# A change to a kernel

A Trainium2 kernel in raw Bass. Each change is traced through the code before it is run; then its result is given, and at the end why.

## The inputs

From the reference program:

~~~python
D_MODEL = 1024
BATCH = 1
SEQ = 256
DEPTH = 2
N_MEM = 256
RMS_EPS = 1e-6
MAX_POS_OFFSET = 1024
MASK_VALUE = -1e30
SSM_GROUPS = 32
SSM_GROUP_CH = 16
SSM_WIDTH = SSM_GROUPS * SSM_GROUP_CH
SSM_STATE = 64
MLA_HEADS = 8
MLA_Q_RANK = 512
MLA_KV_RANK = 256
MLA_NOPE = 64
MLA_ROPE = 32
MLA_V = 64
MLA_WIDTH = MLA_HEADS * MLA_V
ROPE_THETA = 10000.0
Q_BLOCK = 128
HG_HEADS = 4
HG_DK = 128
HG_DV = 128
HG_WIDTH = HG_HEADS * HG_DK
HG_CHUNK = 64
X_HEADS = 4
X_HEAD_DIM = 128
X_WIDTH = X_HEADS * X_HEAD_DIM
D_FF = -(-(8 * D_MODEL) // (3 * 256)) * 256
N_BRANCH = 3
IN_SPLITS = [SSM_WIDTH, MLA_Q_RANK, MLA_KV_RANK, MLA_ROPE,
             HG_HEADS * HG_DK, HG_HEADS * HG_DK, HG_HEADS * HG_DV, HG_HEADS * HG_DV,
             N_BRANCH * D_MODEL]
D_IN = sum(IN_SPLITS)
HEAD_DIM = 64
SWA_Q_HEADS = 8
SWA_KV_HEADS = 2
WINDOW = 128
BLOCK = 128
DIFF_HEADS = 4
DIFF_QK_DIM = 64
DIFF_V_DIM = 2 * DIFF_QK_DIM
D_FF_2 = ((8 * D_MODEL // 3 + 127) // 128) * 128
EPS = 1e-6
def setup_inputs(seed=0):
    out = dict(first_inputs(seed))
    for name, value in second_inputs(seed + 1).items():
        if name != "x":
            out[name + "_2"] = value
    return out
def setup_inputs(seed=0):
    import zlib
    import numpy as np
    out = dict(_drawn_inputs(seed))
    spreads = {}
    factors = {'ssm_lam_re': 8.0,
     'ssm_lam_im': 2.754,
     'ssm_b_re': 3.882,
     'ssm_b_im': 3.739,
     'ssm_c_re': 3.892,
     'ssm_c_im': 3.839,
     'ssm_log_step': 2.934,
     'mla_q_norm': 6.066,
     'norm_cross': 5.526,
     'norm_mem': 2.714,
     'qn_a_2': 8.0,
     'kn_a_2': 8.0,
     'sink_2': 8.0,
     'qn_b_2': 5.236,
     'kn_b_2': 5.571,
     'lk2_2': 3.676,
     'subln_2': 3.592,
     'g_ffn_2': 3.082,
     'conv_b_2': 4.446}
    for name, (base, spread) in spreads.items():
        noise = np.random.default_rng([zlib.crc32(name.encode()), seed]).standard_normal(out[name].shape)
        drawn = base * np.exp(spread * noise) if base else spread * noise
        out[name] = __import__('jax').numpy.asarray(drawn.astype(out[name].dtype))
    for name, factor in factors.items():
        out[name] = (out[name] * factor).astype(out[name].dtype)
    return out
~~~

## The kernel

This version passes the check below. Parts that the changes do not touch are left out, as marked.

~~~python
import itertools
from contextlib import ExitStack
import numpy as np
import concourse.bass as bass
from concourse import mybir
ALU = mybir.AluOpType
ACT = mybir.ActivationFunctionType
F32 = mybir.dt.float32
F32R = mybir.dt.float32r
I32 = mybir.dt.int32
U8 = mybir.dt.uint8
AX_X = mybir.AxisListType.X
P = 128
S = 256
TT = S // P
DM = 1024
KT = DM // P
# ... lines 18 to 23 left out
HEADS = 8
# ... lines 25 to 37 left out
RSLOTS = 4
HSLOTS = 3
# ... lines 40 to 42 left out
def build(nc, T, out):
    with ExitStack() as ctx:
# ... lines 45 to 52 left out
        XN = sb("XN", [P, TT, DM])
        HTH = nc.alloc_sbuf_tensor_at("HTH", [P, KT, S], F32R, offset=ht_at)
        HTF = nc.alloc_sbuf_tensor_at("HTF", [P, KT, S], F32, offset=ht_at)
        HTL = nc.alloc_sbuf_tensor_at("HTL", [P, KT, S], F32R, offset=htl_at)
        HTLF = nc.alloc_sbuf_tensor_at("HTLF", [P, KT, S], F32, offset=htl_at)
        A = sb("A", [P, 6144])
# ... lines 59 to 67 left out
        OT = nc.alloc_sbuf_tensor_at("OT", [P, 8, S], F32, offset=ot_at)
        OTR = nc.alloc_sbuf_tensor_at("OTR", [P, 8, S], F32R, offset=ot_at)
# ... lines 70 to 72 left out
        W = sb("W", [P, RSLOTS, WCOLS])
        WH = sb("WH", [P, HSLOTS, WCOLS], F32R)
        WL = sb("WL", [P, HSLOTS, WCOLS], F32R)
        IDENT = sb("IDENT", [P, P])
# ... lines 77 to 118 left out
        sem = Sems()
        flat = lambda t: t[:, :, :].rearrange("p a b -> p (a b)")
        aff = A[:, 0:FT * S].rearrange("p (f t) -> p f t", t=S)
        gates = A[:, :].rearrange("p (t n) -> p t n", t=TT)
# ... lines 123 to 147 left out
        merged = XN
        oHG = (OTR[:, 0:4, :], OTR[:, 4:8, :])
# ... lines 150 to 152 left out
        oML = OT[:, 4:8, :]
# ... lines 154 to 170 left out
        for name, rows in R1_ROWS:
# ... lines 172 to 181 left out
        bank_order = [(0, 0), (1, 0), (0, 1), (1, 1)]
# ... lines 183 to 205 left out
        split_before = {}
        chunk_before = {}
# ... lines 208 to 210 left out
        def ahead(name):
            upto = split_before[name]
            while (upto < len(splits) and upto < split_before[name] + AHEAD
                   and splits[upto][0] < chunk_before[name] + RSLOTS):
                upto += 1
            return upto
        def wait_full(eng, name, split_to=None):
            b, n = group[name]
            if split_to:
                split_to(ahead(name))
            eng.wait_ge(sem[f"bank_full{b}"], n)
        def bank(name):
            return banks[group[name][0]]
# ... lines 224 to 226 left out
        all_maps = [(tag, l, h) for l in range(DEPTH) for tag, n in (("mla", HEADS), ("cross", XH)) for h in range(n)]
        all_maps += [("a2", l, i) for l in range(DEPTH) for i in range(SWQ + 2 * DFH)]
        map_at = {m: n + 1 for n, m in enumerate(all_maps)}
        with_probs = [m for m in all_maps if m[0] != "a2" or m[2] >= SWQ and m[2] % 2 == 1]
        probs_at = {m: n + 1 for n, m in enumerate(with_probs)}
# ... lines 232 to 247 left out
        def _(pe):
# ... lines 249 to 252 left out
            def begin(*name):
                while done["n"] % BANKS in unfinished:
                    done["n"] += 1
                b = done["n"] % BANKS
                done["n"] += 1
                use = uses[b] = uses.get(b, 0) + 1
                unfinished.add(b)
                assert name not in group, name
                group[name] = (b, use)
                if use > 1:
                    pe.wait_ge(sem[f"bank_free{b}"], use - 1)
                return banks[b]
            def end(ins, *name):
                split_before[name] = len(splits)
                chunk_before[name] = len(chunks)
                unfinished.discard(group[name][0])
                ins.then_inc(sem[f"bank_full{group[name][0]}"], 1)
            def freed(*name):
                wait_freed(pe, name)
            def chunk(name, srcs, k, cols, low="dve"):
                n = len(chunks)
                chunks.append((name, srcs, k, cols))
                if low is None:
                    pe.wait_ge(sem[f"w_full{n % RSLOTS}"], raw_full(n))
                    return n, W[:, n % RSLOTS, 0:k * cols].rearrange("p (k n) -> p k n", k=k)
                m = len(splits)
                splits.append((n, low))
                split_of[n] = m
                s, v = low_done(m)
                pe.wait_ge(sem[s], v)
                chunk_release[n] = (s, v)
                return n, [w[:, m % HSLOTS, 0:k * cols].rearrange("p (k n) -> p k n", k=k) for w in (WH, WL)]
# ... lines 285 to 289 left out
            def release_with(n, gname):
                released(n, f"bank_full{group[gname][0]}", group[gname][1])
            def release(n, ins):
                s = f"w_used{n % RSLOTS}"
                open_at[s] = open_at.get(s, 0) + 1
                ins.then_inc(sem[s], 1)
                released(n, s, open_at[s])
            def rows(name, l, k0, k, c0, cols):
                w = T[name][l]
                return [w[k0 * P:(k0 + k) * P, c0:c0 + cols].rearrange("(k p) n -> p k n", p=P)]
            def product(out, a, b, at_a, at_b, start, stop):
                if not isinstance(a, (list, tuple)):
                    return pe.matmul(out, at_a(a), at_b(b), start=start, stop=stop, skip_group_check=True)
                for i, (x, y) in enumerate(((0, 0), (0, 1), (1, 0))):
                    m = pe.matmul(out, at_a(a[x]), at_b(b[y]), start=(start and i == 0), stop=(stop and i == 2),
                                  skip_group_check=True)
                return m
# ... lines 307 to 309 left out
            def token_steps(tag, wname, l, act, K, c0, cols, low="dve", kstep=2, halves=None):
                ps = [begin(*tag, tt) for tt in range(TT)]
                for k0 in range(0, K, kstep):
                    src, slot = act, lambda k: k
                    if halves and k0 // kstep % 2:
                        n, w = chunk(tag, rows(wname, l, k0, kstep, c0, cols), kstep, cols, "both")
                        src, slot = halves, half_slot
                    else:
                        n, w = chunk(tag, rows(wname, l, k0, kstep, c0, cols), kstep, cols, low)
                    need_rows(act, k0 + kstep)
                    for tt in range(TT):
                        for k in range(kstep):
                            m = product(ps[tt][:, 0:cols], src, w,
                                        lambda a: a[:, slot(k0 + k), tt * P:tt * P + P], lambda b: b[:, k, :],
                                        k0 + k == 0, k0 + k == K - 1)
                        if k0 + kstep == K:
                            end(m, *tag, tt)
                    if k0 + kstep == K:
                        release_with(n, (*tag, TT - 1))
                    else:
                        release(n, m)
                    yield
# ... lines 332 to 340 stand in the diff
                        for h in range(2):
                            m = product(ps[tt, h][:, :], act, w,
                                        lambda a: a[:, at + k, tt * P:tt * P + P],
                                        lambda b: b[:, 0, h * 512:h * 512 + 512], k == 0, k == K - 1)
                            if k == K - 1:
                                end(m, *tag, tt, h)
                    if k == K - 1:
                        release_with(n, (*tag, 1, 1))
# ... lines 349 to 363 stand in the diff
                            chunk_seen(k)
                            ready(k)
                        m = product(ps[tt, h][:, :], act, ws[k][1], lambda a: a[:, slot(k), tt * P:tt * P + P],
                                    lambda b: b[:, 0, h * 512:h * 512 + 512], k == 0, k == K - 1)
                        if (tt, h) == bank_order[-1] and k == K - 2:
                            release(ws[k][0], m)
                    end(m, *tag, tt, h)
                release_with(ws[K - 1][0], (*tag, *bank_order[-1]))
                yield
            def raw_T(n, j, tag):
                for tt in range(TT) if tag else ():
                    freed(*tag, tt, j // 2)
                ps = begin("hT", n, j)
                for k in range(2):
                    for tt in range(TT):
                        m = pe.transpose(ps[:, k * S + tt * P:k * S + tt * P + P],
                                         X[:, tt, (2 * j + k) * P:(2 * j + k) * P + P], IDENT[:, :])
                end(m, "hT", n, j)
            def token_row(n):
                pe.wait_ge(sem["rstd"], n + 1)
                ps = begin("rb", n)
                for tt in range(TT):
# ... lines 386 to 405 stand in the diff
            def feature_steps(tag, wname, l, act, K, c0, tiles, low="dve", kstep=2, extra=0):
                cols = tiles * P + extra
                ps = [begin(*tag, j) for j in range((tiles + 1) // 2)]
                if extra:
                    kr = begin(*tag, "kr")
                for k0 in range(0, K, kstep):
                    n, w = chunk(tag, rows(wname, l, k0, kstep, c0, cols), kstep, cols, low)
                    need_rows(act, k0 + kstep)
                    last = k0 + kstep == K
                    for j in range(tiles):
                        for k in range(kstep):
                            m = product(ps[j // 2][:, (j % 2) * S:(j % 2) * S + S], w, act,
                                        lambda a: a[:, k, j * P:j * P + P], lambda b: b[:, k0 + k, :],
                                        k0 + k == 0 and j % 2 == 0, k0 + k == K - 1)
                        if last and (j % 2 == 1 or j == tiles - 1):
                            end(m, *tag, j // 2)
                    if extra:
                        for tt in range(TT):
                            for k in range(kstep):
                                m = product(kr[:, tt * extra:(tt + 1) * extra], act, w,
                                            lambda a: a[:, k0 + k, tt * P:tt * P + P],
                                            lambda b: b[:, k, tiles * P:cols],
                                            k0 + k == 0 and tt == 0, k0 + k == K - 1)
                        if last:
                            end(m, *tag, "kr")
                    if last:
                        release_with(n, (*tag, "kr" if extra else (tiles - 1) // 2))
                    else:
                        release(n, m)
                    yield
            def norm_T(n, rows=XN):
                for j in range(KT // 2):
# ... lines 438 to 440 left out
                    ps = begin("hT", n, j)
                    for k in range(2):
                        for tt in range(TT):
                            m = pe.transpose(ps[:, k * S + tt * P:k * S + tt * P + P],
                                             rows[:, tt, (2 * j + k) * P:(2 * j + k) * P + P], IDENT[:, :])
                    end(m, "hT", n, j)
# ... lines 447 to 449 left out
            def need_rows(act, k):
                while any(act is t for t in (HT, *whole.values())) and fresh and k > fresh[0][1]:
                    freed(*fresh.pop(0)[0])
            HT = (HTH, HTL)
            def scores(tag, m, qT, kT):
                ps = begin(tag, "s", m)
# ... lines 456 to 458 left out
                end(ins, tag, "s", m)
            def probs_T(tag, m):
                ps = begin(tag, "t", m)
                for kt in range(TT):
                    for tt in range(TT):
                        ins = pe.transpose(ps[:, kt * S + tt * P:kt * S + tt * P + P],
                                           p_buf(tag, m[1])[:, tt, kt * P:kt * P + P], IDENT[:, :])
                end(ins, tag, "t", m)
            def parameters():
                pe.wait_ge(sem["params"], 16 * N_PARAMS)
                pe.wait_ge(sem["ls_rows"], 1)
                ps = begin("par")
                pe.transpose(ps[:, 0:NR1], R1[0:NR1, :], IDENT[0:NR1, 0:NR1])
                pe.transpose(ps[:, C3:CLS], R3[0:4 * PAIRS + KT, :], IDENT[0:4 * PAIRS + KT, 0:4 * PAIRS + KT])
                m = pe.transpose(ps[:, CLS:CLS + 32], LSB, IDENT[0:32, 0:32])
                end(m, "par")
            pe.wait_ge(sem["mix_rows"], 16)
            pe.wait_ge(sem["consts"], 1)
            ps = begin("par0")
            m = pe.transpose(ps[:, 0:16], R1[0:16, :], IDENT[0:16, 0:16])
            end(m, "par0")
            def ssm_b(l):
                pe.wait_ge(sem["ssm_rows"], 16 * 12 * (l + 1))
                for c in range(2):
                    ps = begin("bT", l, c)
                    for q in range(4):
                        m = pe.transpose(ps[:, q * P:q * P + P], brow[c][:, 4 * q:4 * q + 4, :].rearrange("p a b -> p (a b)"),
                                         IDENT[:, :])
                    end(m, "bT", l, c)
            def ssm_c(l):
                for c in range(2):
                    ps = begin("cT", l, c)
                    for q in range(4):
                        m = pe.transpose(ps[:, q * P:q * P + P], crow[c][:, q, :, :].rearrange("p a b -> p (a b)"),
                                         IDENT[:, :])
                    end(m, "cT", l, c)
            def ssm_in(l, q):
# ... lines 496 to 499 left out
                for j in range(4):
                    ps = begin("bu", l, q, j)
# ... lines 502 to 505 left out
                    end(m, "bu", l, q, j)
            def ssm_out(l, q):
                pe.wait_ge(sem["ct_ready"], 2 * (l + 1))
                pe.wait_ge(sem["states"], 4 * l + q + 1)
                ps = begin("y", l, q)
# ... lines 511 to 514 left out
                end(m, "y", l, q)
# ... lines 516 to 535 left out
            def to_T(tag, src, tiles, wait=None):
                if wait:
                    pe.wait_ge(*wait)
                for j in range((tiles + 1) // 2):
                    ps = begin(*tag, j)
                    for k in range(min(2, tiles - 2 * j)):
                        for tt in range(TT):
                            m = pe.transpose(ps[:, k * S + tt * P:k * S + tt * P + P], src(tt, 2 * j + k), IDENT[:, :])
                    end(m, *tag, j)
            nrm = 0
            for l in range(DEPTH):
# ... lines 547 to 557 left out
                def ssm_u(*qs):
                    src = HTLF
                    ws = {}
                    for half in range(2):
                        for q in qs:
                            if half == 0:
                                begin("u", l, q)
                                cols = T["w_in"][l][:, q * P:q * P + P].rearrange("(k p) n -> p k n", p=P)
# ... lines 566 to 604 left out
                if l == 0:
                    ssm_b(0)
                    pe.wait_ge(sem["params_later"], 16 * N_LATER)
                    ps = begin("par2")
                    for c in range(DEPTH):
                        m = pe.transpose(ps[:, c * NR2:(c + 1) * NR2], R2[c][0:NR2, :], IDENT[0:NR2, 0:NR2])
                    end(m, "par2")
# ... lines 612 to 637 left out
                token_out(("uq", l, 0), "mla_w_uq", l, qlT, 4, 0, 512, low=None)
                latent_sums()
                token_out(("uq", l, 1), "mla_w_uq", l, qlT, 4, 512, 256, low=None)
                if l == 0:
                    ssm_out(l, 2)
                for h in range(2):
                    token_out(("ukv", l, h), "mla_w_ukv", l, kvlT, 2, h * 512, 512, low=None)
# ... lines 645 to 647 left out
                for n in range(2):
                    if l == 0 and n == 1:
                        ssm_out(l, 3)
                    token_out(("gate", l, n), "w_in", l, HTF, KT, 3360 + 512 * n, 512, low=None, halves=mix_half)
                level(l, 0)
                for n in range(2, 6):
                    token_out(("gate", l, n), "w_in", l, HTF, KT, 3360 + 512 * n, 512, low=None, halves=mix_half)
# ... lines 655 to 657 left out
                def glu(h):
                    token_out(("glu", l, h, 1), "ssm_w_glu", l, UT, 4, DM + h * 512, 512, low=None, halves=glu_half)
                    token_out(("glu", l, h, 0), "ssm_w_glu", l, UT, 4, h * 512, 512, low=None, halves=glu_half)
                def mla_in(which, tok):
                    for j in range(HEADS // 2):
                        ps = begin(which, l, j)
                        for k in range(2):
                            for tt in range(TT):
                                m = pe.transpose(ps[0:QD, k * S + tt * P:k * S + tt * P + P],
                                                 tok[:, tt, (2 * j + k) * QD:(2 * j + k) * QD + QD], IDENT[:, :])
                        end(m, which, l, j)
# ... lines 669 to 679 left out
                for tt in range(TT):
                    ps = begin("ho", l, tt)
# ... lines 682 to 687 left out
                    end(m, "ho", l, tt)
                mla_in("qT", qtok)
                glu(1)
                to_T(("hoT", l), lambda tt, h: HV[:, tt, h * P:h * P + P], 4, wait=(sem["ho_ready"], 2 * (l + 1)))
# ... lines 692 to 694 left out
                token_out_wide(("yh", l), "hg_w_o", l, oHG, 4, low="both")
                input_from("hT", nrm)
                nrm += 1
                feature_out(("ck", l), "x_w_kv", l, HT, KT, 0, 4, low="pool")
                token_out(("cv", l), "x_w_kv", l, HT, KT, 512, 512, low="pool")
                def mla_pv(h):
                    freed("mla", "t", (l, h))
                    if h % 2 == 0:
                        begin("mo", l, h // 2)
                    ps = bank(("mo", l, h // 2))
                    for kt in range(TT):
                        m = pe.matmul(ps[64 * (h % 2):64 * (h % 2) + 64, 0:S], vtok[:, kt, h * VD:h * VD + VD],
                                      PT[h % 2][:, kt, :], start=(kt == 0), stop=(kt == TT - 1), skip_group_check=True)
                    if h % 2 == 1:
                        end(m, "mo", l, h // 2)
                for h in range(HEADS + 3):
                    if h < HEADS:
                        freed("qT", l, h // 2)
                        freed("kT", l, h // 2)
                        scores("mla", (l, h), qTm[0:QD, h, :], kTm[0:QD, h, :])
                    if 2 <= h < HEADS + 2:
                        pe.wait_ge(sem["probs"], probs_at["mla", l, h - 2])
# ... lines 717 to 726 stand in the diff
                queries = feature_steps(("cq", l), "x_w_q", l, HT, KT, 0, 4)
                next(queries)
                for j in range(2, 4):
                    raw_T(nrm, j, ("wo", l))
                for _ in queries:
                    pass
                nrm += 1
                for j in range(2):
                    freed("ck", l, j)
                    freed("cq", l, j)
                    freed("cv", l, j)
                for h in range(XH + 3):
                    if h < XH:
                        scores("cross", (l, h), cqT[:, h, :], ckT[:, h, :])
# ... lines 741 to 743 left out
                    if h >= 3:
                        g = h - 3
                        freed("cross", "t", (l, g))
                        ps = begin("co", l, g)
# ... lines 748 to 750 left out
                        end(m, "co", l, g)
                    if h == XH + 1:
                        input_from("co", l, per=1, tiles=XH)
                        output = wide_steps(("xo", l), "x_w_o", l, HT, 4, low="pool", after=nrm, at=4)
# ... lines 755 to 758 left out
                def ffn(tag, wup, wdown, l, n, before, after):
                    input_from("hT", n)
                    for j in range(FT // 2):
# ... lines 762 to 764 left out
                        ps = [begin(tag, l, 2 * j + i) for i in range(2)]
                        for k0 in range(0, KT, 2):
                            srcs = [T[wup][l][k0 * P:(k0 + 2) * P, half * DFF + 2 * j * P:half * DFF + 2 * (j + 1) * P]
                                    .rearrange("(k p) n -> p k n", p=P) for half in range(2)]
                            c, w = chunk((tag, l, j), srcs, 2, 512)
                            need_rows(HT, k0 + 2)
                            for i in range(2):
                                for half in range(2):
                                    for k in range(2):
                                        c0 = half * 256 + i * P
                                        m = product(ps[i][:, half * S:half * S + S], w, HT,
                                                    lambda a: a[:, k, c0:c0 + P], lambda b: b[:, k0 + k, :],
                                                    k0 + k == 0 and half == 0, k0 + k == KT - 1)
                                if k0 + 2 == KT:
                                    end(m, tag, l, 2 * j + i)
                            if k0 + 2 == KT:
                                release_with(c, (tag, l, 2 * j + 1))
                            else:
                                release(c, m)
                            if (j, k0) == (0, 0):
                                raw_T(n, 2, before)
                                raw_T(n, 3, before)
                            if (j, k0) == (0, KT - 2):
                                token_row(n)
                    ps = {(tt, h): begin(tag + "d", l, tt, h) for tt in range(TT) for h in range(2)}
# ... lines 790 to 794 left out
                    for k in range(FT if after is None else FT - 2):
                        c, w = chunk((tag + "d", l), rows(wdown, l, k, 1, 0, DM), 1, DM)
                        seen(k)
                        low_ready(k)
                        for tt in range(TT):
                            for h in range(2):
                                m = product(ps[tt, h][:, :], inner if k < 4 else HT, w,
                                            lambda a: a[:, k % KT, tt * P:tt * P + P],
                                            lambda b: b[:, 0, h * 512:h * 512 + 512], k == 0, k == FT - 1)
                                if k == FT - 1:
                                    end(m, tag + "d", l, tt, h)
                        if k == FT - 1:
                            release_with(c, (tag + "d", l, 1, 1))
                        else:
                            release(c, m)
                    if after is not None:
                        for _ in last_two((tag + "d", l), wdown, l, HT, FT, ps, after, "dve", lambda k: k % KT,
# ... lines 812 to 816 left out
            for l in range(DEPTH):
# ... lines 818 to 822 left out
                def qk_T(unit, js):
                    pe.wait_ge(sem["roped2"], NU * l + unit + 1)
                    for j in js:
                        ps = begin("qk2", l, j)
                        for k in range(2):
                            for tt in range(TT):
                                m = pe.transpose(ps[:, k * S + tt * P:k * S + tt * P + P], srcs[2 * j + k](tt), IDENT[:, :])
                        end(m, "qk2", l, j)
                def proj(j, kstep=2):
                    return token_steps(("p2", l, j), "w_in_2", l, HT2, KT, 512 * j, 512 if j < 4 else 256, low=None,
                                       kstep=kstep)
                def window_scores(h):
                    r = 64 * (h % 2)
                    ps = begin("a2", "s", (l, h))
# ... lines 837 to 960 left out
        def low_parts(eng, who, done, upto):
            for m in range(done[0], min(upto, len(splits))):
                n, low = splits[m]
                if low == who:
                    width = chunks[n][2] * chunks[n][3]
# ... lines 966 to 1037 left out
        def _(pool):
            count = [0]
            def link(ins):
                count[0] += 1
                ins.then_inc(sem["pool_chain"], 1)
                pool.wait_ge(sem["pool_chain"], count[0])
            def signal(ins, name, value):
                ins.then_inc(sem[name], 1)
                pool.wait_ge(sem[name], value)
# ... lines 1047 to 1096 left out
            def both_parts(m):
                n, _ = splits[m]
                width = chunks[n][2] * chunks[n][3]
# ... lines 1100 to 1103 left out
                high, low, raw = WH[:, m % HSLOTS, 0:width], WL[:, m % HSLOTS, 0:width], W[:, n % RSLOTS, 0:width]
# ... lines 1105 to 1107 left out
            def split_to(upto):
                for m in range(lows[0], min(upto, len(splits))):
                    if splits[m][1] == "both":
                        both_parts(m)
                        lows[0] = m + 1
                    else:
                        low_parts(pool, "pool", lows, m + 1)
            def halves_of(dst, src, *ks):
                pair = lambda t, k: t[:, k:k + 2, :].rearrange("p a b -> p (a b)")
                for k in ks:
                    high, low = pair(dst[0], half_slot(k)), pair(dst[1], half_slot(k))
# ... lines 1119 to 1184 left out
        def _(act):
            count = [0]
            def link(ins):
                count[0] += 1
                ins.then_inc(sem["act_chain"], 1)
                act.wait_ge(sem["act_chain"], count[0])
            def signal(ins, name, value):
                ins.then_inc(sem[name], 1)
                act.wait_ge(sem[name], value)
            def free_after(ins, *name):
                b, n = group[name]
                ins.then_inc(sem[f"bank_free{b}"], 1)
                act.wait_ge(sem[f"bank_free{b}"], n)
# ... lines 1198 to 1203 left out
            def split_to(upto):
                for m in range(highs[0], min(upto, len(splits))):
                    n, who = splits[m]
                    if who == "both":
                        continue
                    width = chunks[n][2] * chunks[n][3]
                    act.wait_ge(sem[f"w_full{n % RSLOTS}"], raw_full(n))
                    if m >= HSLOTS:
                        s, v = split_release[m - HSLOTS]
                        act.wait_ge(sem[s], v)
                    signal(copy(WH[:, m % HSLOTS, 0:width], W[:, n % RSLOTS, 0:width]), "high", high_done(m))
                highs[0] = max(highs[0], upto)
            def full(*name):
                wait_full(act, name, split_to)
# ... lines 1218 to 1255 left out
            def norm_rows(n, src, dst=XN):
                split_to(ahead(("hT", n, 0)) - 1)
                act.wait_ge(sem["rstd"], n + 1)
                for h in range(2):
                    cols = slice(512 * h, 512 * h + 512)
# ... lines 1261 to 1273 left out
            def evict(dst, *name, width=512, func=ACT.Copy, scale=1.0, split=True):
                wait_full(act, name, split_to if split else None)
                free_after(act.activation(dst, bank(name)[:, 0:width], func, scale=scale), *name)
# ... lines 1277 to 1324 left out
            def high_of(k, n, *name, at=0, dst=HTH):
                split_to(max(split_before[name], ahead(name) - 1))
                wait_full(act, name)
                highs_done[0] += 1
                signal(copy(dst[:, at + k:at + k + n, :].rearrange("p a b -> p (a b)"), bank(name)[:, 0:n * S]),
                       "in_high", highs_done[0])
# ... lines 1331 to 1381 left out
            for l in range(DEPTH):
# ... lines 1383 to 1416 left out
                def take_hg():
                    for tt in range(TT):
                        evict(HG[:, tt, :], "hg", l, tt, func=ACT.Silu)
                if l == 0:
                    evict(RB, "rb", mix_norm, width=S)
                for q in range(2):
                    tables(l, q)
                if l:
                    evict(RB, "rb", mix_norm, width=S)
# ... lines 1426 to 1429 left out
                if l == 0:
                    ssm_weights(0)
                    evict(PAR[:, C2:C3], "par2", width=DEPTH * NR2)
                    take_bu(l, 0)
                    take_bu(l, 1)
                for j in range(2):
                    evict(two(HK, j), "hf", l, j, func=ACT.Sigmoid)
                for j in range(2):
                    evict(two(HQ, j), "hq", l, j, func=ACT.Silu)
# ... lines 1439 to 1450 left out
                evict(HSSQ[:, 0, 0:4], "lssq", l, width=4)
                act.wait_ge(sem["lat_rstd"], l + 1)
                for part, width in ((0, 512), (1, 256)):
                    for tt in range(TT):
                        evict(qtok[:, tt, part * 512:part * 512 + width], "uq", l, part, tt, width=width,
                              scale=HRSTD[:, 0, tt:tt + 1])
                for half in range(2):
                    for tt in range(TT):
                        name = ("ukv", l, half, tt)
                        full(*name)
# ... lines 1461 to 1464 left out
                        free_after(copy(vt, ps[:, :, NOPE:P], HRSTD[:, 0, 2 + tt:3 + tt]), *name)
                if l == 0:
                    setup_rest()
                def level_exps(i):
                    m = P if i == 8 else LEVELS[i - 1]
                    act.wait_ge(sem["level_diff"], 8 * l + i)
                    if i >= 3:
                        full("lev", l, i - 2, 1)
# ... lines 1473 to 1476 left out
                def gate(n):
                    for tt in range(TT):
                        evict(gates[:, tt, n * 512:n * 512 + 512], "gate", l, n, tt, func=ACT.Sigmoid)
                if l == 1:
                    for tt in range(TT):
                        for h in range(2):
                            full("ffd", l - 1, tt, h)
# ... lines 1484 to 1495 left out
                def glu_gate(h):
                    for tt in range(TT):
                        if 4 * l + 2 * h + tt >= 2:
                            act.wait_ge(sem["glu_used"], 4 * l + 2 * h + tt - 1)
                        evict(PB[:, 1024 + 512 * tt:1536 + 512 * tt], "glu", l, h, 1, tt, func=ACT.Sigmoid)
                def take_T(which, dst):
                    for j in range(HEADS // 2):
                        full(which, l, j)
                        free_after(copy(dst[0:QD, 2 * j:2 * j + 2, :].rearrange("p a b -> p (a b)"),
# ... lines 1505 to 1507 left out
                evict(hA2.rearrange("p a b -> p (a b)"), "lev", l, 8, 0)
                for tt in range(TT):
                    full("ho", l, tt)
# ... lines 1511 to 1514 left out
                act.wait_ge(sem["mem_rows"], 16 * (l + 1))
                norm_sums(nrm, memX, memSq)
                norm_rows(nrm, memX, memX)
                for j in range(2):
                    high_of(2 * j, 2, "hoT", l, j, dst=oHG[0])
                norm_cols(nrm, "norm_mem", l)
                nrm += 1
                for j in range(2):
                    evict(two(ckT, j), "ck", l, j)
                for tt in range(TT):
                    evict(cv[:, tt, :], "cv", l, tt)
                for h in range(HEADS + 3):
                    if h < HEADS:
                        exps("mla", (l, h), h)
# ... lines 1529 to 1535 stand in the diff
                nrm += 1
                for j in range(2):
                    evict(two(cqT, j), "cq", l, j, scale=P ** -0.5)
                for h in range(XH + 3):
                    if h < XH:
                        exps("cross", (l, h), h)
                    if 2 <= h < XH + 2:
                        take_PT("cross", (l, h - 2), h - 2)
                    if h >= 3:
                        high_of(h - 3, 1, "co", l, h - 3, at=4)
                norm_in(nrm, "norm_ffn", l, ("xo", l))
                evict(RB, "rb", nrm, width=S)
                nrm += 1
                for f in range(FT):
                    if (l, f) == (0, 6):
                        ssm_weights(1)
                    split_to(ahead(("ff", l, f)))
# ... lines 1553 to 1557 left out
            split_to(split_before["ffd", DEPTH - 1, 1, 1])
# ... lines 1559 to 1565 left out
            link(copy(IDENTR[:, :], IDENT[:, :]))
# ... lines 1567 to 1569 left out
            for l in range(DEPTH):
                if l:
                    own_gain = lambda k: gain("g_attn_2", l, k, KT)
                    split_to(split_before["f2d", l - 1, 1, 1])
# ... lines 1574 to 1577 left out
                else:
                    for tt in range(TT):
                        act.wait_ge(sem["x_final"], tt + 1)
                        ins = act.activation(PB[:, 1024 * tt:1024 * tt + 1024], X[:, tt, :], ACT.Square, scale=DM ** -0.5,
# ... lines 1582 to 1586 left out
                def take_proj(j):
                    for tt in range(TT):
                        width = 512 if j < 4 else 256
# ... lines 1590 to 1596 left out
                        evict(proj2[:, tt, 512 * j:512 * j + width], "p2", l, j, tt, width=width,
                              scale=roots[:, tt:tt + 1], split=False)
                def take_qk(*js):
                    for j in js:
                        evict(two(qkT, j), "qk2", l, j, split=False)
                def out_squares(g):
                    full("do", l, g)
# ... lines 1604 to 1632 left out
                out_base = split_before["p2", l, 4, TT - 1]
                split_to(out_base + 2)
                for j in range(2):
                    high_of(2 * j, 2, "yaT", l, j)
# ... lines 1637 to 1670 left out
        def _(dve):
            count = [0]
            def link(ins):
                count[0] += 1
                ins.then_inc(sem["dve_chain"], 1)
                dve.wait_ge(sem["dve_chain"], count[0])
            def signal(ins, name, value):
                ins.then_inc(sem[name], 1)
                dve.wait_ge(sem[name], value)
            def free_after(ins, *name):
                b, n = group[name]
                ins.then_inc(sem[f"bank_free{b}"], 1)
                dve.wait_ge(sem[f"bank_free{b}"], n)
            lows = [0]
            def split_to(upto):
                low_parts(dve, "dve", lows, upto)
            def full(*name):
                wait_full(dve, name, split_to)
# ... lines 1689 to 1692 left out
            def norm_rows(n, src, dst=XN):
                dve.wait_ge(sem["rstd"], n + 1)
                for h in range(2):
                    cols = slice(512 * h, 512 * h + 512)
# ... lines 1697 to 1772 left out
            def low_of(k, n, *name, at=0, dst=(HTH, HTL)):
                lows_done[0] += 1
                part = lambda t: t[:, at + k:at + k + n, :].rearrange("p a b -> p (a b)")
                split_to(max(split_before[name], ahead(name) - 1))
                dve.wait_ge(sem["in_high"], lows_done[0])
                free_after(tt_(part(dst[1]), bank(name)[:, 0:n * S], part(dst[0]).bitcast(F32), ALU.subtract), *name)
# ... lines 1779 to 1822 left out
            def normalize(tag, m, i):
                if tag == "cross":
                    wait_freed(dve, (tag, "s", m))
                else:
                    dve.wait_ge(sem["exps"], HEADS * m[0] + i + 1)
# ... lines 1828 to 1917 left out
            def ssm_weights(l, steps=range(3)):
# ... lines 1919 to 1924 left out
                for g in range(2):
                    if g + 1 not in steps:
                        continue
                    rows = slice(64 * g, 64 * g + 64)
# ... lines 1929 to 1967 left out
            for l in range(DEPTH):
# ... lines 1969 to 2048 left out
                def level_take(i):
                    for b in range(TT):
                        full("lev", l, i, b)
# ... lines 2052 to 2054 left out
                        free_after(ins, "lev", l, i, b)
                def rope(tt):
# ... lines 2057 to 2062 left out
                    for v, o, nh in ((q, NOPE, HEADS), (kr, 0, 1)):
# ... lines 2064 to 2074 left out
                    signal(dve.tensor_copy(ktok[:, tt, :].rearrange("p (h c) -> p h c", c=QD)[:, :, NOPE:QD],
                                           kr.broadcast_to([P, HEADS, ROPE])), "mla_roped", 2 * l + tt + 1)
# ... lines 2077 to 2089 left out
                for q in range(4):
                    full("y", l, q)
                def glu_out(h):
                    for tt in range(TT):
                        cols = slice(h * 512, h * 512 + 512)
                        wait_freed(dve, ("glu", l, h, 1, tt))
                        name = ("glu", l, h, 0, tt)
                        full(*name)
                        free_after(tt_(merged[:, tt, cols], bank(name)[:, :], PB[:, 1024 + 512 * tt:1536 + 512 * tt], ALU.mult), *name)
                        signal(tt_(merged[:, tt, cols], merged[:, tt, cols], gates[:, tt, cols], ALU.mult),
# ... lines 2100 to 2108 left out
                                           AX_X, ALU.add))
                link(ts_(HSSQ[:, 0, 8:16], HSSQ[:, 0, 8:16], 1.0 / P, EPS, ALU.mult, ALU.add))
                link(rsqrt(HRSTD[:, 0, 8:16], HSSQ[:, 0, 8:16], SMALL[:, 32:40], SMALL[:, 40:48].bitcast(I32)))
                for tt in range(TT):
                    o = HV[:, tt, :].rearrange("p (h e) -> p h e", h=HGH)
                    r = HRSTD[:, 0, 8 + 4 * tt:12 + 4 * tt].rearrange("p (h o) -> p h o", o=1).broadcast_to([P, HGH, P])
                    full("ho", l, 1)
                    free_after(tt_(o, bank(("ho", l, tt))[:, :].rearrange("p (h e) -> p h e", h=HGH), r, ALU.mult),
                               "ho", l, tt)
                    signal(tt_(HV[:, tt, :], HV[:, tt, :], HG[:, tt, :], ALU.mult), "ho_ready", 2 * l + tt + 1)
                glu_out(1)
                norm_rows(nrm, memX, memX)
                for j in range(2):
                    low_of(2 * j, 2, "hoT", l, j, dst=oHG)
# ... lines 2123 to 2146 stand in the diff
                add_halves(nrm, "norm_cross", l, ("wo", l))
                nrm += 1
                dve.wait_ge(sem["rstd"], nrm)
                for h in range(XH + 3):
                    if h < XH:
                        row_max("cross", (l, h), h, P ** -0.5, None)
                    if 1 <= h < XH + 1:
                        normalize("cross", (l, h - 1), h - 1)
                    if h >= 3:
                        low_of(h - 3, 1, "co", l, h - 3, at=4)
                add_halves(nrm, "norm_ffn", l, ("xo", l))
                split_to(ahead(("ff", l, 0)))
                wait_freed(dve, ("rb", nrm))
                nrm += 1
                def ff_mul(f):
                    dve.wait_ge(sem["ffn_gate"], FT * l + f + 1)
                    free_after(tt_(aff[:, f, :], aff[:, f, :], bank(("ff", l, f))[:, S:2 * S], ALU.mult), "ff", l, f)
# ... lines 2164 to 2176 left out
            for tt in range(TT):
                ins = stt(X[:, tt, :], X[:, tt, :], RSTD[:, nrm, tt:tt + 1], M[:, 0:DM], ALU.mult, ALU.mult)
# ... lines 2179 to 2187 left out
            for l in range(DEPTH):
# ... lines 2189 to 2191 left out
                for c, (trig, half) in enumerate(((0, 0), (0, 1), (1, 0), (1, 1))):
# ... lines 2193 to 2235 left out
                def window_norm():
# ... lines 2237 to 2240 left out
                    for tt in range(TT):
                        full("so", l, tt)
                        r = SUM[:, 0:SWQ, tt:tt + 1].broadcast_to([P, SWQ, HD])
                        free_after(tt_(yat[:, tt, :].rearrange("p (h d) -> p h d", d=HD),
# ... lines 2245 to 2338 left out
~~~

## The check

Each version is built for the chip and then run in the instruction-level simulator with its race detector on. The run must end, and the outputs must be finite and agree with the reference within bounds. A version can fail by a data race, a semaphore race, a deadlock, NaN or inf, wrong values, a read of memory that it has not written, or a refusal by the build. The simulator fills memory that was never written with NaN and refuses most reads of bytes that still belong to an earlier tile. The race detector takes semaphore waits and drains, with what follows from them, as order. Queue order serves between TensorE's matmuls and transposes, except in the row-tile case below; on another engine it does not order a compute instruction's write after an earlier compute instruction's read, whatever the distance. It also counts as data races, when nothing orders them, two engines on one PSUM bank and 32-partition quadrant, reads included; two matmuls from different row tiles of one tiling mode into one bank and quadrant; and two Pool instructions in which different Q7 cores both read or both write the same 16 partitions, the cores being counted from each operand's start partition. A wait on an engine's compute instruction covers its earlier compute instructions. Most reads of SBUF or PSUM bytes last written under another tensor's name are refused, padding included.

## Change 1, to the kernel above

~~~diff
--- before.py
+++ after.py
@@ -332,9 +332,10 @@
             def token_out_wide(*args, **how):
                 for _ in wide_steps(*args, **how):
                     pass
-            def wide_steps(tag, wname, l, act, K, low="dve", after=None, at=0):
+            def wide_steps(tag, wname, l, act, K, low="dve", after=None, at=0, between=None):
                 ps = {(tt, h): begin(*tag, tt, h) for tt in range(TT) for h in range(2)}
-                for k in range(K if after is None else K - 2):
+                by_bank = after is not None or between is not None
+                for k in range(K - 2 if by_bank else K):
                     n, w = chunk(tag, rows(wname, l, k, 1, 0, DM), 1, DM, low)
                     need_rows(act, k + 1)
                     for tt in range(TT):
@@ -349,15 +350,18 @@
                     else:
                         release(n, m)
                     yield
-                if after is not None:
+                if by_bank:
                     yield from last_two(tag, wname, l, act, K, ps, after, low, lambda k: at + k,
-                                        lambda k: need_rows(act, k + 1))
-            def last_two(tag, wname, l, act, K, ps, n, low, slot, ready, chunk_seen=lambda k: None):
+                                        lambda k: need_rows(act, k + 1), between=between)
+            def last_two(tag, wname, l, act, K, ps, n, low, slot, ready, chunk_seen=lambda k: None, between=None):
                 ws = {}
                 for tt, h in bank_order:
                     if (tt, h) == bank_order[-1]:
-                        raw_T(n, 0, tag)
-                        raw_T(n, 1, tag)
+                        if between:
+                            between()
+                        else:
+                            raw_T(n, 0, tag)
+                            raw_T(n, 1, tag)
                     for k in (K - 2, K - 1):
                         if k not in ws:
                             ws[k] = chunk(tag, rows(wname, l, k, 1, 0, DM), 1, DM, low)
@@ -386,20 +390,6 @@
                     m = pe.matmul(ps[:, tt * P:tt * P + P], RSTD[:, n, tt:tt + 1].broadcast_to([P, P]), IDENT[:, :], start=(tt == 0),
                                   stop=(tt == TT - 1), skip_group_check=True)
                 end(m, "rb", n)
-            def token_out_by_bank(tag, wname, l, act, K):
-                ws = [chunk(tag, rows(wname, l, k, 1, 0, DM), 1, DM, None) for k in range(K)]
-                for tt in range(TT):
-                    for h in range(2):
-                        ps = begin(*tag, tt, h)
-                        for k in range(K):
-                            n, w = ws[k]
-                            m = product(ps[:, :], act, w, lambda a: a[:, k, tt * P:tt * P + P],
-                                        lambda b: b[:, 0, h * 512:h * 512 + 512], k == 0, k == K - 1)
-                            if (tt, h) == (1, 1) and k < K - 1:
-                                release(n, m)
-                        end(m, *tag, tt, h)
-                        chunk_before[*tag, tt, h] -= K
-                release_with(ws[-1][0], (*tag, 1, 1))
             def feature_out(*args, **how):
                 for _ in feature_steps(*args, **how):
                     pass
@@ -717,10 +707,23 @@
                         probs_T("mla", (l, h - 2))
                     if h >= 3:
                         mla_pv(h - 3)
+                def merge_T(j):
+                    ps = begin("mg", l, j)
+                    for k in range(2):
+                        for tt in range(TT):
+                            m = pe.transpose(ps[:, k * S + tt * P:k * S + tt * P + P],
+                                             merged[:, tt, (2 * j + k) * P:(2 * j + k) * P + P], IDENT[:, :])
+                    end(m, "mg", l, j)
+                def first_merge():
+                    pe.wait_ge(sem["merged"], 4 * l + 2)
+                    merge_T(0)
+                    merge_T(1)
                 for j in range(HEADS // 2):
                     freed("mo", l, j)
-                token_out_by_bank(("ym", l), "mla_w_o", l, oML, 4)
-                to_T(("mg", l), lambda tt, k: merged[:, tt, k * P:k * P + P], KT, wait=(sem["merged"], 4 * (l + 1)))
+                token_out_wide(("ym", l), "mla_w_o", l, oHG, 4, between=first_merge)
+                pe.wait_ge(sem["merged"], 4 * (l + 1))
+                merge_T(2)
+                merge_T(3)
                 input_from("mg", l)
                 token_out_wide(("wo", l), "w_out", l, HT, KT, after=nrm)
                 input_from("hT", nrm)
@@ -1529,7 +1532,8 @@
                     if 2 <= h < HEADS + 2:
                         take_PT("mla", (l, h - 2), h - 2)
                     if h >= 4 and h % 2 == 0:
-                        evict(oML[:, (h - 4) // 2, :], "mo", l, (h - 4) // 2, width=S)
+                        high_of((h - 4) // 2, 1, "mo", l, (h - 4) // 2, dst=oHG[0])
+                split_to(split_before["ym", l, *bank_order[-1]])
                 for j in range(4):
                     high_of(2 * j, 2, "mg", l, j)
                 norm_in(nrm, "norm_cross", l, ("wo", l))
@@ -2123,24 +2127,25 @@
                 norm_cols(nrm, "norm_mem", l)
                 nrm += 1
                 def add_branch(tag, n):
-                    for tt in range(TT):
-                        for h in range(2):
-                            name = (tag, l, tt, h)
-                            cols = slice(h * 512, h * 512 + 512)
-                            g = gates[:, tt, n * DM + h * 512:n * DM + h * 512 + 512]
-                            full(*name)
-                            free_after(tt_(g, g, bank(name)[:, :], ALU.mult), *name)
-                            ins = tt_(merged[:, tt, cols], merged[:, tt, cols], g, ALU.add)
-                            if tag == "ym":
-                                signal(ins, "merged", 4 * l + 2 * tt + h + 1)
-                            else:
-                                link(ins)
+                    for i, (tt, h) in enumerate(bank_order):
+                        name = (tag, l, tt, h)
+                        cols = slice(h * 512, h * 512 + 512)
+                        g = gates[:, tt, n * DM + h * 512:n * DM + h * 512 + 512]
+                        full(*name)
+                        free_after(tt_(g, g, bank(name)[:, :], ALU.mult), *name)
+                        ins = tt_(merged[:, tt, cols], merged[:, tt, cols], g, ALU.add)
+                        if tag == "ym":
+                            signal(ins, "merged", 4 * l + i + 1)
+                        else:
+                            link(ins)
                 add_branch("yh", 2)
-                for h in range(HEADS + 1):
+                for h in range(HEADS + 3):
                     if h < HEADS:
                         row_max("mla", (l, h), h, QD ** -0.5, MASK[:, :, :])
-                    if h >= 1:
+                    if 1 <= h < HEADS + 1:
                         normalize("mla", (l, h - 1), h - 1)
+                    if h >= 4 and h % 2 == 0:
+                        low_of((h - 4) // 2, 1, "mo", l, (h - 4) // 2, dst=oHG)
                 add_branch("ym", 1)
                 for j in range(4):
                     low_of(2 * j, 2, "mg", l, j)
~~~

### Trace

1. The hunks in order.
 - `wide_steps` gains `between`; with it the last two chunks go through `last_two`.
 - `last_two` calls `between()` instead of two `raw_T` before bank (1,1).
 - `token_out_by_bank` is deleted, with its raw chunks and its `chunk_before[...] -= K`.
 - PE: `ym` becomes a split product from `oHG`; `merge_T`/`first_merge` transpose `merged` in two halves; semaphore `merged`.
 - ACT: `mo` goes to `oHG[0]` through `high_of` (semaphore `in_high`), plus a `split_to`.
 - DVE: `add_branch` follows `bank_order`; the MLA loop runs to `HEADS + 3` with `low_of` into `oHG[1]`.

2. Operands of the new `ym` product. `oHG` is a tuple, so `product` takes three matmuls per k with `w` a pair (WH, WL); `low` is "dve", so `chunk` returns that pair. Types are F32R on both sides. `high_of(j, 1, "mo", ...)` writes OTR row j, 256 columns, from `bank(name)[:, 0:S]`. `mla_pv` fills partitions 0-63 and 64-127 of that bank, columns 0:256, before `end`. The bytes are written under OTR and read under OTR. ACT and DVE may both read PSUM. Legal.

3. Can the `mo` parts overwrite `oHG` while `yh` still reads it? ACT waits for `bank_full` of `mo`, incremented by a PE matmul issued after all `yh` matmuls. The Trainium skill's TensorE page says MATMULs complete in program order, so `yh` has read. DVE waits `in_high` after ACT. PE waits `freed("mo", l, j)` for all four before `ym`, and that free is now DVE's, after the low write. Closed.

4. Does `in_high` stay paired? ACT's printed order in this layer loop: hoT 2, mo 4, mg 4, co 4. DVE's: hoT 2, mo 4, mg 4, co 4. Equal. The DVE and ACT reads of the `mo` bank are ordered by the same wait.

5. Does the longer MLA loop cycle? At h=4 DVE does row_max 4, normalize 3, then waits for high mo 0. ACT at h=4 does exps 4, take_PT 2, high mo 0. PE at h=4 does scores 4, probs_T 2 (needs normalize 2, DVE's h=3), then pv 1, which ends mo 0. At h=10, PE pv 7 ends mo 3, and ACT and DVE take it. No cycle.

6. `merged` order. `bank_order` is (0,0),(1,0),(0,1),(1,1), so value 4l+2 means columns 0:512 of both token tiles are done. `merge_T(0)` and `merge_T(1)` read columns 0:256 and 256:512. `merge_T(2)` and `(3)` follow the 4(l+1) wait. Data order is right.

7. Trip by trip through `ym` on PE. Let its splits be m0..m0+3 and chunks n0..n0+3, and the first `wo` splits m0+4, m0+5 (chunks n0+4, n0+5).
 - k=0 and k=1 run over all banks; `release` for m0 and m0+1.
 - `last_two`, bank (0,0): `chunk` is called for k=2 and k=3, so m0+2 and m0+3 exist; `end` sets `split_before = m0+4`, `chunk_before = n0+4`.
 - Banks (1,0) and (0,1): the same, no release.
 - Before (1,1): `between()`, that is `pe.wait_ge(sem["merged"], 4 * l + 2)`.
 - Only after that, in (1,1): `release(ws[k][0], m)` for k = K-2, then `release_with` for k = 3.
 So the WH/WL slot of m0+2 is not released before DVE has signalled `merged` twice.

8. What must DVE do before that signal? `full("ym", l, 0, 0)` is `wait_full(dve, name, split_to)`, which first runs `split_to(ahead(name))`. `ahead` starts at m0+4 and adds up to AHEAD splits whose chunk is below n0+4+RSLOTS = n0+8. Chunks n0+4 and n0+5 qualify. The deleted `chunk_before[*tag, tt, h] -= K` gave a bound of n0+4 and so no lookahead at all; that guard is gone.

9. How large is AHEAD? Its line is left out. Two printed lines bear on it: `split_to(max(split_before[name], ahead(name) - 1))` and, in ACT's `norm_rows`, `split_to(ahead(("hT", n, 0)) - 1)`. With AHEAD 1 the first could never exceed `split_before`, so its `max` would do nothing beyond that. With AHEAD 2 the second stops one split short. AHEAD of at least 2 is therefore the consistent reading, though inferred.

10. With AHEAD 2, DVE must make the low parts of m0+4 and m0+5 before it looks at bank (0,0). m0+4 reuses the slot of m0+1, released at k=1: fine. m0+5 reuses the slot of m0+2. The high part on ACT says `s, v = split_release[m - HSLOTS]` and `act.wait_ge(sem[s], v)`: it waits for the release of m0+2, which step 7 places after `first_merge`. A low part is formed against its high part; the wait in `low_parts` is left out, but it needs either that high or the same slot.

11. Can ACT be ahead of this by another route? After the loop, `split_to(split_before["ym", l, *bank_order[-1]])` reaches m0+3. `high_of(0, 2, "mg", l, 0)` calls `split_to(max(m0+4, m0+6-1))`, making m0+4 only, then waits for `mg` 0. That bank ends inside `first_merge`, after the `merged` wait. So ACT's high of m0+5 also lies behind `mg` 0. The added `split_to` does not help.

12. Cycle: PE waits `merged` >= 4l+2; DVE, inside `full("ym", l, 0, 0)`, waits for split m0+5; that needs the release of m0+2 by PE in bank (1,1), after the wait. It closes at l = 0 on every schedule, given AHEAD >= 2.

13. Does the existing `wo` use of `last_two` refute this? There `raw_T` waits `freed(*tag, tt, 0)`, the same shape, but its freeing code, `add_halves`, is left out and may bound its splits as `norm_rows` does. It neither refutes nor proves.

14. Remaining places. PSUM banks: `ym` takes four and `mg` four, as before; earlier users are freed by DVE or ACT ahead of `ym`. `add_branch("yh")` uses `full` too, but `yh` runs without `by_bank`, so its held slots are released without waiting for DVE. The `mg` writes into HTH wait on a PE instruction after the `ck` and `cv` reads. No further fault.

15. Weighing: data, types and `merged` counts hold up. The one failure is the split lookahead in `full` on the `ym` banks against the two chunks held across `first_merge`. If AHEAD were 1, the riskiest access would be the half-way transpose of `merged`, closed by the 4l+2 wait. The printed lines favour AHEAD 2, so the forecast is a deadlock among PE, DVE and ACT in layer 0.

Verdict before the run: it deadlocks (chance of passing: 24 in 100).

### Result

The version deadlocked.

~~~text
DeadlockException: Deadlock detected!
simulate(): machine quiescent with 8 timeline(s) still parked — deadlock:
  Core 0: DVE waits for ACT, ACT waits for PE, PE waits for DVE.
  Core 0: DVE is stuck at I-17188 (TensorTensor, kernel.py:972): high (Sem158) is 13 and must be >= 14. ACT I-12946 (Activation, kernel.py:1201) would add 1, but comes 8 instructions after I-12933, where ACT is stuck; 322 more instructions would add to it.
  Core 0: ACT is stuck at I-12933 (Activation, kernel.py:1201): bank_full6 (Sem116) is 17 and must be >= 18. PE I-1404 (Matmult, kernel.py:714) would add 1, but comes 4 instructions after I-1400, where PE is stuck; 55 more instructions would add to it.
  Core 0: PE is stuck at I-1400 (EventSemaphore, just before kernel.py:714): merged (Sem147) is 0 and must be >= 2. DVE I-17193 (TensorTensor, kernel.py:2136) would add 1, but comes 3 instructions after I-17188, where DVE is stuck; 7 more instructions would add to it.
  Core 0: SP is stuck at I-10669 (DMACopy, kernel.py:1034): low_dve (Sem146) is 5 and must be >= 6. DVE I-17188 (TensorTensor, kernel.py:972) would add 1, but DVE is stuck at it; 306 more instructions would add to it.
  Core 0: PL is stuck at I-12064 (TensorScalarPtr, kernel.py:1073): ssq_half (Sem159) is 0 and must be >= 1. ACT I-12997 (Activation, kernel.py:1231) would add 1, but comes 36 instructions after I-12933, where ACT is stuck; 8 more instructions would add to it.
~~~

## Trying a fix

Steps 7 to 12 found it: DVE I-17188 is the lookahead low part (high 13, needs 14), ACT I-12933 the `mg` 0 copy (`bank_full6` 17, needs 18), PE I-1400 `merged` 0, needs 2. The repair restores the zero lookahead that `chunk_before[*tag, tt, h] -= K` gave every `ym` bank.

~~~diff
--- before.py
+++ after.py
@@ -373,4 +373,6 @@
                             release(ws[k][0], m)
                     end(m, *tag, tt, h)
+                    if between:
+                        chunk_before[*tag, tt, h] -= RSLOTS
                 release_with(ws[K - 1][0], (*tag, *bank_order[-1]))
                 yield
~~~

For each `ym` bank `ahead` now stops at m0+4, so DVE makes only this product's low parts. All four banks need it: ACT copies the high part of m0+5 only after the `mg` copies, the last of which need `merged` at 4(l+1). The `mg` calls still stop after m0+4, whose slot is released at k=1. The risk is a hidden race or wrong values in the split `ym` operands or half-way transposes, which the first run never reached; the trace found none. Chance of passing: 80 in 100.

The patched version passed the check.

The run confirms that the lowered bound ends the deadlock (the patched version was not run on a chip). It cures the fault: DVE no longer prepares `wo` splits before it takes the `ym` banks, a lookahead given up. That `mg` calls "stop after m0+4" rests on the left-out AHEAD. "which the first run never reached" is false for the `ym` operands: PE had issued three banks' matmuls when it parked; only their values stayed unchecked.

## Why change 1 failed

The rule comes from the code: before it gives a signal, an engine must not wait for work that is queued, on any engine, behind a wait for that signal. Here `full(*name)` in `add_branch` prepares splits before the signal that PE awaits in `between()`. Before the change, `ym` used raw chunks and had no splits. The reduction by K, equal to RSLOTS, kept DVE from preparing `wo` splits before it took a `ym` bank, and PE waited for `merged` only after the product. The waits are real semaphore waits, so a chip would hang too (not run).

The trace in hindsight. The forecast before the first run was right. Step 15 is false in part: it has no deadlock if AHEAD were 1. DVE would then still run `split_to` up to `ahead`, so to split m0+4, while ACT's `max(split_before[name], ahead(name) - 1)` stops at m0+3 before `mg` 0, and the same loop closes. Steps 8 and 11 decided it. Step 12 closes the loop through the slot release of m0+2; that edge also holds, but the message's edge is step 11's ACT wait. Step 9 rested on an inference about AHEAD, whose line is left out; a stuck `high` wait alone would fit 1 as well, but the counts fit 2: `high` 14 is four `ck`, four `cv`, four `ym` and two `wo` splits, and `low_dve` 6 is four `ym` and two `wo`, if the left-out lines make no earlier ones. Step 10 rested on the left-out wait in `low_parts`; the message shows DVE waiting on `high` there. Step 13's doubt about `wo` stays unexplained by printed lines, though the patched version runs it without deadlock. The patched version showed no second fault.

To carry over. When a change makes the PE wait for a consumer in the middle of a product, list everything that the consumer waits for before it signals, weight splits prepared ahead included, and follow each wait through the other engines back to the PE. Also check which bound a deleted bookkeeping line, such as `chunk_before[*tag, tt, h] -= K`, had put on that lookahead.
